# A change to a kernel

A Trainium2 kernel in raw Bass. Each change is traced through the code before it is run; then its result is given, and at the end why.

## The inputs

From the reference program:

~~~python
D_MODEL = 1024
BATCH = 1
SEQ = 256
DEPTH = 2
CHUNK = 64
N_MIXERS = 2
GLA_HEADS = 4
GLA_DK = D_MODEL // 2
GLA_DV = D_MODEL
GLA_DK_HEAD = GLA_DK // GLA_HEADS
GLA_DV_HEAD = GLA_DV // GLA_HEADS
GLA_GATE_RANK = 16
GLA_GATE_TAU = 16.0
GLA_IN_WIDTH = 2 * GLA_DK + 2 * GLA_DV + GLA_GATE_RANK
ATT_HEADS = 16
ATT_HEAD_DIM = D_MODEL // ATT_HEADS
LEFT_CHUNKS = 8
BAND = (LEFT_CHUNKS + 1) * CHUNK
MAX_REL = 128
N_REL = 2 * MAX_REL + 1
D_FF = 4 * D_MODEL
DEEPNORM_ALPHA = (2.0 * DEPTH) ** 0.25
DEEPNORM_BETA = (8.0 * DEPTH) ** -0.25
LN_EPS = 1e-5
RMS_EPS = 1e-6
NEG_INF = -1e30
N_GLA_LAYERS = (DEPTH + 1) // 2
N_ATT_LAYERS = DEPTH // 2
DEPTH_2 = 1
POOL_WIDTH = D_MODEL // 2
POOL_GROUPS = 4
POOL_GROUP_DIM = POOL_WIDTH // POOL_GROUPS
POOL_WINDOWS = (2, 4, 8, 16)
N_HEADS = 8
HEAD_DIM = 64
ATTN_WIDTH = N_HEADS * HEAD_DIM
ROT_DIM = HEAD_DIM // 4
ROPE_THETA = 500000.0
IDX_HEADS = 8
IDX_DIM = 64
TOPK_MAX = 256
Q_BLOCK = 128
N_BRANCH = 2
D_FF_2 = 2816
def setup_inputs(seed=0):
    out = dict(first_inputs(seed))
    for name, value in second_inputs(seed + 1).items():
        if name != "x":
            out[name + "_2"] = value
    return out
def setup_inputs(seed=0):
    import zlib
    import numpy as np
    out = dict(_drawn_inputs(seed))
    spreads = {}
    factors = {'gla_b_gk': 4.377,
     'gla_g_norm': 6.865,
     'att_b_in': 4.776,
     'att_rel_bias': 4.151,
     'conv_b_2': 4.264}
    for name, (base, spread) in spreads.items():
        noise = np.random.default_rng([zlib.crc32(name.encode()), seed]).standard_normal(out[name].shape)
        drawn = base * np.exp(spread * noise) if base else spread * noise
        out[name] = __import__('jax').numpy.asarray(drawn.astype(out[name].dtype))
    for name, factor in factors.items():
        out[name] = (out[name] * factor).astype(out[name].dtype)
    return out
~~~

## The kernel

This version passes the check below. Parts that the changes do not touch are left out, as marked.

~~~python
from contextlib import ExitStack
import numpy as np
import concourse.bass as bass
from concourse import mybir
F32 = mybir.dt.float32
F32R = mybir.dt.float32r
I32 = mybir.dt.int32
ACT = mybir.ActivationFunctionType
ALU = mybir.AluOpType
AX = mybir.AxisListType
P = 128
D = 1024
KT = D // P
S = 256
ST = S // P
DEPTH = 2
CHUNK = 64
NCH = S // CHUNK
GLA_H, GLA_DK, GLA_DV, GLA_RANK = 4, 128, 256, 16
ATT_H, HD = 16, 64
# ... lines 21 to 23 left out
LN_EPS, RMS_EPS = 1e-5, 1e-6
# ... lines 25 to 35 left out
N_RAW, N_SPLIT, N_ADA_RING = 4, 2, 3
# ... lines 37 to 52 left out
VEC = {}
# ... lines 54 to 58 left out
class Tok:
    def __init__(self, sem, base, loop=None, step=None):
        self.sem, self.base, self.loop, self.step = sem, base, loop, step
    def value(self, loop, i):
        if self.loop is None:
            return self.base
        step = self.step if self.step is not None else self.loop.per.get(self.sem, 0)
# ... lines 66 to 82 left out
class Queues:
# ... lines 84 to 86 left out
        self.done = {k: sem(f"{k}_done") for k in self.items}
        self.count = {}
# ... lines 89 to 94 left out
        self.count[s] = self.count.get(s, 0) + by
        return Tok(s, self.count[s], self.loop)
    def add(self, engine, make, waits, inc=None, by=1):
        flat = []
        def spread(ws):
            for w in ws:
                if isinstance(w, (list, tuple)):
                    spread(w)
                elif w is not None:
                    flat.append(w)
        spread(waits)
        s = self.done[engine] if inc is True else inc
        tok = self.token(s, by) if s is not None else None
        self.items[engine].append((make, flat, s, by, self.loop))
        return tok
    def pe(self, make, *waits, inc=None):
        return self.add("pe", make, waits, inc)
    def act(self, make, *waits, inc=True):
        return self.add("act", make, waits, inc)
    def dve(self, make, *waits, inc=True):
        return self.add("dve", make, waits, inc)
    def pool(self, make, *waits, inc=True):
        return self.add("pool", make, waits, inc)
# ... lines 118 to 129 left out
    def emit(self, name, e):
        seen = {}
        def wait(w, loop):
# ... lines 133 to 137 left out
            if seen.get(id(w.sem), 0) < v:
# ... lines 139 to 158 left out
def build(nc, weights, ada, vecs, x_in, w_gk2, rel_bias, pool_w, rope, pool_count, out):
    with ExitStack() as ctx:
        def sb(name, shape, dt=F32):
            return ctx.enter_context(nc.sbuf_tensor(name, shape, dt))
        def sem(name):
            return ctx.enter_context(nc.semaphore(name))
# ... lines 165 to 181 left out
        dev = sb("dev", [P, KT, S])
# ... lines 183 to 185 left out
        mods = [sb(f"mods{i}", [P, 48]) for i in range(DEPTH)]
# ... lines 187 to 191 left out
        minus_half = sb("minus_half", [P, ST])
        root = sb("root", [P, 2 * ST])
        rstd = sb("rstd", [P, S])
        diag = rstd[:, :].rearrange("p (t n) -> p t n", t=ST)
        ones_sq = sb("ones_sq", [P, P])
        square = sb("square", [P, KT, S])
# ... lines 198 to 200 left out
        class Arena:
            def __init__(self, tag):
                self.tag, self.at = tag, arena_at
            def __call__(self, name, shape, dt=F32):
                n = 4 * int(np.prod(shape[1:]))
                t = nc.alloc_sbuf_tensor_at(f"{self.tag}_{name}", shape, dt, offset=self.at)
# ... lines 207 to 209 left out
        ps = ctx.enter_context(nc.psum_tensor("ps", [P, 8, 512], F32))
        work = [ps[:, b, :] for b in range(2)]
        y_acc = ps[:, 2:6, :].rearrange("p a (b n) -> p (a b) n", b=2)
        mean_ps = ps[:, 6, 0:S]
        rstd_ps = ps[:, 7, S:2 * S]
# ... lines 215 to 222 left out
        def split(j):
            size = SIZES[j]
            r, h = j % N_RAW, j % N_SPLIT
            free = Tok(chunk_done, j - N_SPLIT + 1, q.loop, 4 if q.loop else None) if j >= N_SPLIT else None
            landed = at_chunk(raw_full[r], j, N_RAW, 16)
            q.add("act", lambda e: e.activation(weight_hi[h][:, 0:size], weight_raw[r][:, 0:size], ACT.Copy),
                  [landed, free], hi_full[h])
            q.add("dve", lambda e: e.tensor_tensor(weight_lo[h][:, 0:size], weight_raw[r][:, 0:size],
                                                   weight_hi[h][:, 0:size].bitcast(F32), ALU.subtract),
                  [at_chunk(hi_full[h], j, N_SPLIT, 1), free], lo_full[h])
# ... lines 233 to 238 left out
        def chunk_products(j, groups, waits=(), steps=None):
            hi_in = at_chunk(hi_full[j % N_SPLIT], j, N_SPLIT, 1)
            lo_in = at_chunk(lo_full[j % N_SPLIT], j, N_SPLIT, 1)
            first = True
            last = len(groups) - 1
            for n, (o, a, b, start, lo, extra) in enumerate(groups):
                w = list(extra)
                if first:
# ... lines 247 to 249 left out
                first = False
                pe(lambda e, o=o, a=a, b=b, start=start: e.matmul(o, a, b, start=start, stop=False,
                                                                  skip_group_check=True),
                   *w, inc=chunk_done if n == last else None)
# ... lines 254 to 256 left out
        def products(hi, lo, wide, nk, outs, m_hi, m_lo, k0=0, ready=None, fresh=True, token_major=False):
            wh, wl = (w[:, 0:nk * wide].rearrange("p (k n) -> p k n", k=nk) for w in (hi, lo))
            first, second = [], []
            seen_banks = set()
            for n, (o, bank) in enumerate(outs):
                for k in range(nk):
                    start = fresh and k == 0 and (bank not in seen_banks)
                    if token_major:
# ... lines 265 to 272 left out
                    first.append((o, tri[0][0], tri[0][1], start, 0, extra))
                    first.append((o, tri[1][0], tri[1][1], False, 0, ()))
                    second.append((o, tri[2][0], tri[2][1], False, 2 if not second else 1, ()))
                    seen_banks.add(bank)
            return first + second
        def project(evac, act_k=KT, ready=None, wide=256, token_major=False, cols=None, m=None, nk=KT):
            j, hi, lo = next_chunk()
            w = stream["bank"]
            stream["bank"] += 1
            b = w % 2
            free = None
            if w >= 2:
                free = Tok(bank_free[b], w // 2, q.loop, 2 if q.loop else None)
                if q.loop and q.uses == 2:
                    free.step = 1
            hi_m, lo_m = m if m else (act_hi, act_lo)
            width = cols if token_major and cols else S
            n_out = ST if token_major else wide // P
            outs = [(work[b][:, n * S:n * S + width], b) for n in range(n_out)]
            done = chunk_products(j, products(hi, lo, wide, nk, outs, hi_m, lo_m, ready=ready,
                                              token_major=token_major), waits=[free])
            evac(work[b].rearrange("p (n t) -> p n t", n=2), done, bank_free[b])
            return done
# ... lines 296 to 298 left out
        def y_tiles(first, n):
            return [(y_acc[:, first + i, :], 2 + (first + i) // 2) for i in range(n)]
        ada_state = {"n": 0}
        def ada_chunk(extra=()):
            n = ada_state["n"]
            ada_state["n"] += 1
            r = n % N_ADA_RING
            k = n % KT
            g = n // KT % (ADA_COLS // CW)
            a = ada_acc[:, g * CW:(g + 1) * CW]
            before = ada_state.get("tok")
            landed = Tok(ada_full[r], (n // N_ADA_RING + 1) * 16)
            if k == 0:
                t = q.add("dve", lambda e: e.tensor_scalar(a, ada_raw[r][:, :], c_act[:, 0:1], None, ALU.mult),
                          [landed, ada_state["c"], *extra], ada_used)
            else:
                t = q.add("dve", lambda e: e.scalar_tensor_tensor(out=a, in0=ada_raw[r][:, :], scalar=c_act[:, k:k + 1],
                                                                  in1=a, op0=ALU.mult, op1=ALU.add),
                          [landed, before], ada_used)
            ada_state["tok"] = t
            load_ada(n + N_ADA_RING, t)
            return t
        def mods_of(layer, g, *waits):
            first = 16 * g
            m_ps = ps[:, 7, 0:16]
            t = None
            for n in range(16):
                t = pe(lambda e, n=n: e.matmul(ps[:, 7, n:n + P], ada_acc[:, (first + n) * P:(first + n + 1) * P],
                                               ones_sq[:, :], start=True, stop=True, skip_group_check=True),
                       *((ada_state["tok"], ada_state.get("mods"), consts, waits) if n == 0 else ()),
                       inc=True if n == 15 else None)
            b = VEC["b_ada"] + 48 * layer + first
            ada_state["mods"] = dve(lambda e: e.tensor_tensor(mods[layer][:, first:first + 16], m_ps,
                                                              vec[:, b:b + 16], ALU.add), t)
            ada_state["summed"] = t
            return ada_state["mods"]
        def mod(layer, which, n=None):
            if n is None:
                return mods[layer][:, which * KT:(which + 1) * KT]
            return mods[layer][:, which * KT + n:which * KT + n + 1]
# ... lines 339 to 353 left out
        consts = [pool(lambda e: e.memset(ones_sq[:, :], 1.0)),
                  pool(lambda e: e.memset(ones_d[:, :], 1.0 / D)),
                  pool(lambda e: e.memset(minus_half[:, :], -0.5))]
        t = pool(lambda e: e.memset(ident[:, :], 0.0))
        consts.append(pool(lambda e: e.affine_select(out=ident[:, :], in_=ident[:, :], compare_op=ALU.not_equal,
                                                     fill=1.0, base=0, pattern=[[-1, P]], channel_multiplier=1), t))
        consts = consts[-1]
        ar = Arena("gla")
        g_q = ar("q", [P, GLA_H, S])
        g_k = ar("k", [P, GLA_H, S])
        g_v = ar("v", [P, ST, D])
        g_sg = ar("sg", [P, KT, S])
        g_la = ar("la", [P, GLA_H * S])
        g_e = ar("e", [P, GLA_H * S])
        g_en = ar("en", [P, GLA_H * S])
        g_scan = g_sg[:, 0:GLA_H, :].rearrange("p h t -> p (h t)")
        g_qn = ar("qn", [P, GLA_H, S])
        g_kn = g_en[:, :].rearrange("p (h t) -> p h t", h=GLA_H)
        g_kp = g_e[:, :].rearrange("p (h t) -> p h t", h=GLA_H)
        g_dec = ar("dec", [P, GLA_H * NCH])
        g_gk = ar("gk", [P, S])
        g_w2 = ar("w2", [GLA_RANK, GLA_H * P])
# ... lines 376 to 382 stand in the diff
        t = pool(lambda e: e.memset(g_fwd[:, :], 1.0))
        pool(lambda e: e.memset(g_bwd[:, :], 1.0))
        for i in range(2):
            t = pool(lambda e, i=i: e.memset(a_at[i][:, :, :], 0.0))
        scan_v = g_scan.rearrange("p (c t) -> p c t", t=CHUNK)
        fwd_v, bwd_v = (m[:, :].rearrange("p (a t) -> p a t", a=ST) for m in (g_fwd, g_bwd))
        pool(lambda e: e.memset(scan_v[:, :, 0:1], 0.0), t)
        pool(lambda e: e.affine_select(out=fwd_v, in_=fwd_v, compare_op=ALU.is_ge, fill=0.0, base=0,
                                       pattern=[[0, ST], [1, P]], channel_multiplier=-1))
        t = pool(lambda e: e.affine_select(out=bwd_v, in_=bwd_v, compare_op=ALU.is_gt, fill=0.0, base=0,
                                           pattern=[[0, ST], [-1, P]], channel_multiplier=1))
        pool(lambda e: e.memset(fwd_v[0:CHUNK, :, CHUNK:P], 0.0), t)
        gla_consts = pool(lambda e: e.memset(bwd_v[CHUNK:P, :, 0:CHUNK], 0.0), t)
        def queue_weight_loads():
            j = 0
            while j < len(SIZES):
                run = 1
                pat = SIZES[j:j + 4]
# ... lines 401 to 423 left out
        def split_activation(src, n, hi, lo, *waits, free=()):
            h = act(lambda e: e.activation(hi, src, ACT.Copy), *waits, *free)
            return [h, dve(lambda e: e.tensor_tensor(lo, src, hi.bitcast(F32), ALU.subtract), h, *waits, *free)]
        def modulate(src, a, b, tmp, ready):
            def first(k):
                scale, bias = a(k), b(k) if b else 0.0
                how = ACT.Identity if b else ACT.Copy
                h = act(lambda e: e.activation(act_hi[:, k, :], src(k), how, bias=bias, scale=scale), ready(k))
                if k % 2:
                    t = act(lambda e: e.activation(tmp(k), src(k), how, bias=bias, scale=scale), ready(k))
                elif b:
                    t = dve(lambda e: e.tensor_scalar(tmp(k), src(k), scale, bias, ALU.mult, ALU.add), ready(k))
                else:
                    t = dve(lambda e: e.tensor_scalar(tmp(k), src(k), scale, None, ALU.mult), ready(k))
                return [h, t]
            def second(k, ht):
                return dve(lambda e: e.tensor_tensor(act_lo[:, k, :], tmp(k), act_hi[:, k, :].bitcast(F32),
                                                     ALU.subtract), ht)
            return first, second
        def pipelined(n, first, second, before=None):
            out, f = [], {}
            for k in range(n + 1):
                if k < n:
                    if before:
                        before(k)
                    f[k] = first(k)
# ... lines 450 to 472 stand in the diff
            if centre:
                for k in range(KT):
                    t = pe(lambda e, k=k: e.matmul(mean_ps, ones_d[:, :], dev[:, k, :], start=(k == 0),
                                                   stop=(k == KT - 1), skip_group_check=True),
                           z_toks[k], *(free if k == 0 else ()), inc=True if k == KT - 1 else None)
                mean_t = t
                cent = []
                for h in range(4):
                    d = dev[:, 2 * h:2 * h + 2, :]
                    cent.append(dve(lambda e, d=d: e.tensor_tensor(
                        d, d, mean_ps.unsqueeze(1).broadcast_to([P, 2, S]), ALU.subtract), mean_t))
            else:
                cent = [z_toks[2 * h:2 * h + 2] for h in range(4)]
            sq_t = []
# ... lines 487 to 494 stand in the diff
                              sq_t[k // 2], cent[k // 2])
            if u_of:
                first, second = u_of(lambda k: used[k])
                ready = pipelined(KT, first, second, before)
            else:
                ready = []
                for k in range(KT):
                    before(k)
            state["rstd_read"] = used[KT - 1]
            xs = [x_of(k, used[k]) for k in range(KT)] if x_of else []
            return ready, xs
        def residual(y_done, gate, x_toks, scale_x, free_dev):
            out_t = []
            for k in range(KT):
                if gate is None:
                    if k % 2 == 0:
                        t = dve(lambda e, k=k: e.tensor_tensor(dev[:, k:k + 2, :], y_acc[:, k:k + 2, :],
                                                               res[:, k:k + 2, :], ALU.add),
                                y_done, x_toks[k], x_toks[k + 1], *free_dev)
                    out_t.append(t)
                else:
                    out_t.append(dve(lambda e, k=k: e.scalar_tensor_tensor(
                        out=dev[:, k, :], in0=y_acc[:, k, :], scalar=gate[:, k:k + 1], in1=res[:, k, :],
                        op0=ALU.mult, op1=ALU.add), y_done, x_toks[k], *free_dev))
            return out_t
        state = {}
        def layer_norm_stage(idx, y_done, gate_t, sc, sh, next_vec_t):
            z = residual([y_done, gate_t], gate1, state["x"], ALPHA, state["dev_free"])
# ... lines 523 to 525 left out
            if sc is not None:
                t = dve(lambda e: e.scalar_tensor_tensor(out=norm_scale[:, 0, :], in0=sc, scalar=1.0, in1=lg,
                                                         op0=ALU.add, op1=ALU.mult), next_vec_t, *w)
                t1 = dve(lambda e: e.scalar_tensor_tensor(out=norm_scale[:, 1, :], in0=sc, scalar=1.0, in1=lb,
# ... lines 530 to 534 left out
                def u_of(used):
                    return modulate(lambda k: dev[:, k, :], lambda k: norm_scale[:, 0, k:k + 1],
                                    lambda k: norm_scale[:, 1, k:k + 1], lambda k: square[:, k, :],
                                    lambda k: [used(k), vt])
                def x_of(k, nt):
                    return act(lambda e: e.activation(res[:, k, :], dev[:, k, :], ACT.Identity,
                                                      bias=alpha_ln[:, 1, k:k + 1], scale=alpha_ln[:, 0, k:k + 1]),
                               nt, z[k], *vt)
                ready, xs = norm(LN_EPS, z, True, x_of, u_of, state["ps_free"])
            else:
                def x_only(k, nt):
                    return act(lambda e: e.activation(res[:, k, :], dev[:, k, :], ACT.Identity,
                                                      bias=vec[:, b0 + k:b0 + k + 1], scale=vec[:, g0 + k:g0 + k + 1]),
                               nt, z[k])
                ready, xs = norm(LN_EPS, z, True, x_only, None, state["ps_free"])
            state["x"] = xs
            state["z"] = z
            state["dev_free"] = [xs, ready, state["rstd_read"]]
            state["norm_scale_free"] = state["dev_free"]
            state["ps_free"] = state["dev_free"]
            return ready
        def rms_stage(vname, z, next_u=True):
            def u_of(used):
                return modulate(lambda k: dev[:, k, :], lambda k: v_of(vname, k), None, lambda k: square[:, k, :], used)
            def x_of(k, nt):
                return act(lambda e: e.activation(res[:, k, :], dev[:, k, :], ACT.Copy, scale=v_of(vname, k)), nt)
            ready, xs = norm(RMS_EPS, z, False, None if next_u else x_of, u_of if next_u else None, state["ps_free"])
            if next_u:
                state["dev_free"] = [ready, state["rstd_read"]]
                state["ps_free"] = state["dev_free"]
# ... lines 565 to 568 left out
        ada_state["c"] = dve(lambda e: e.tensor_tensor(c_act[:, :], c_act[:, :], vec[:, VEC["c"]:VEC["c"] + KT],
                                                       ALU.mult), t)
        for _ in range(KT):
            ada_chunk()
        for j in range(N_SPLIT):
            split(j)
        mt = mods_of(0, 0)
        t = dve(lambda e: e.tensor_scalar(norm_scale[:, 0, :], mod(0, 1), 1.0, None, ALU.add), mt)
        first, second = modulate(lambda k: res[:, k, :], lambda k: norm_scale[:, 0, k:k + 1], lambda k: mod(0, 0, k),
                                 lambda k: square[:, k, :], lambda k: [t, t_load])
        ready = pipelined(KT, first, second)
        state["x"] = [act(lambda e, k=k: e.activation(res[:, k, :], res[:, k, :], ACT.Copy, scale=ALPHA), ready[k])
                      for k in range(KT)]
        state["dev_free"], state["ps_free"] = [], []
        state["norm_scale_free"] = ready
        box = {}
        def evac_gk(b, done, s):
            box["gk"] = q.add("act", lambda e: e.activation(g_gk[:, :], b[:, 0, :], ACT.Copy), [done], s)
        project(evac_gk, wide=P, ready=ready)
        gate_ps = ps[:, 2:4, :].rearrange("p a (b n) -> p (a b) n", b=2)
        for h in range(GLA_H):
            t = pe(lambda e, h=h: e.matmul(gate_ps[:, h, :], g_w2[:, h * P:(h + 1) * P], g_gk[0:GLA_RANK, :],
                                           start=True, stop=True, skip_group_check=True),
                   box["gk"], t_w2, inc=True if h == GLA_H - 1 else None)
        la = g_la[:, :]
        zt = [dve(lambda e, h=h: e.tensor_scalar(g_la[:, h * S:(h + 1) * S], gate_ps[:, h, :], v_of("b_gk", h), None,
                                                 ALU.add), t) for h in range(GLA_H)]
        gate_read = zt[-1]
# ... lines 597 to 601 left out
        cum = dve(lambda e: e.tensor_tensor_scan(out=la, data0=g_scan, data1=g_en[:, :], initial=0.0,
                                                 op0=ALU.mult, op1=ALU.add), t, gla_consts, zt, a)
# ... lines 604 to 606 left out
        cum4 = la.rearrange("p (c t) -> p c t", t=CHUNK)
        end_t = dve(lambda e: e.tensor_tensor(g_qn[:, :, :].rearrange("p h (c t) -> p (h c) t", t=CHUNK),
                                              cum4[:, :, CHUNK - 1:CHUNK].broadcast_to([P, GLA_H * NCH, CHUNK]), cum4,
                                              ALU.subtract), cum)
        e_end = act(lambda e: e.activation(la, g_qn[:, :, :].rearrange("p h t -> p (h t)"), ACT.Exp, scale=TAU),
                    end_t, e_pos, e_neg)
        e3 = lambda m: m[:, :].rearrange("p (h t) -> p h t", h=GLA_H)
        dec_t = act(lambda e: e.activation(g_dec[:, :], g_e[:, CHUNK - 1::CHUNK], ACT.Copy), e_pos)
        def evac_to(dst, eng, scale=1.0, key=None):
            def evac(b, done, s):
                box.setdefault(key, []).append(
                    q.add("act", lambda e: e.activation(dst, b, ACT.Copy, scale=scale), [done], s) if eng == "act"
                    else q.add("dve", lambda e: e.tensor_scalar(dst, b, scale, None, ALU.mult), [done], s))
            return evac
        for n in range(2):
            project(evac_to(g_q[:, 2 * n:2 * n + 2, :], "act", GLA_DK ** -0.5, "q"))
            ada_chunk()
        for n in range(2):
            project(evac_to(g_k[:, 2 * n:2 * n + 2, :], "act", 1.0, "k"))
            ada_chunk()
        mul = lambda o, a, b: (lambda e: e.tensor_tensor(o, a, b, ALU.mult))
        qn_t = dve(mul(g_qn[:, :, :], g_q[:, :, :], e3(g_en)), box["q"], e_neg, e_end)
        qf_t = dve(mul(g_q[:, :, :], g_q[:, :, :], e3(g_e)), e_pos, qn_t)
# ... lines 630 to 646 stand in the diff
            for t in range(ST):
                c = slice(t * P, (t + 1) * P)
                pe(lambda e, t=t, c=c: e.matmul(a_ps[:, t, :], g_kn[:, h, c], g_q[:, h, c], start=True, stop=True,
                                                skip_group_check=True), kn_t, qf_t, gate_read, prev and prev["a"])
                pe(lambda e, t=t, c=c: e.matmul(a_ps[:, 2 + t, :], g_kp[:, h, c], g_qn[:, h, c], start=True,
                                                stop=True, skip_group_check=True), kp_t, qn_t)
# ... lines 653 to 677 stand in the diff
            for v in range(2):
# ... lines 679 to 686 stand in the diff
                    o_mm = pe(lambda e, v=v, c=c: e.matmul(
# ... lines 688 to 702 stand in the diff
                t = act(lambda e: e.activation(sg, b, ACT.Sigmoid), done)
# ... lines 704 to 715 stand in the diff
                       gh[k // 2]["og"], box["sg"])
        def rounded(k):
            t = gated(k)
# ... lines 719 to 725 stand in the diff
                done = accumulate(y_tiles(n * tiles, tiles), m or (act_hi, act_lo), nk=nk, wide=wide,
                                  waits=waits if n == 0 else (), ready=ready if n == 0 else None)
                if ada_n:
# ... lines 729 to 738 stand in the diff
        def up_down(tag, ready, y_read, n_blocks, n_tiles, evac_up, buffers, in_loop=None, after_first=None, after_loop=None):
            hid_hi, hid_lo = buffers
            buf = {("y", 0): None, ("y", 1): None, ("split", 0): None, ("split", 1): None}
            base_j = stream["j"]
            def up(i, block, ready=None):
                p = i % 2
                def evac(b, done, s):
                    buf[("split", p)] = evac_up(block, p, b, done, s, buf[("y", p)], buf[("split", p)])
                project(evac, ready=ready)
            def down(i, fresh=False):
                p = i % 2
                j, hi, lo = next_chunk()
                buf[("y", p)] = chunk_products(
                    j, products(hi, lo, D, n_tiles, y_tiles(0, KT), hid_hi[p], hid_lo[p], fresh=fresh),
                    waits=[buf[("split", p)], y_read if fresh else None])
                return buf[("y", p)]
            up(0, 0, ready)
            if after_first:
                after_first()
# ... lines 758 to 788 left out
        def mlp(tag, ready, y_read, in_loop=None, after_first=None, after_loop=None):
            ar = Arena(tag)
            relu_buf = [ar(f"relu{i}", [P, 2, S]) for i in range(2)]
            sq_buf = [ar(f"sq{i}", [P, 2, S]) for i in range(2)]
            hid_hi = [ar(f"hi{i}", [P, 2, S], F32R) for i in range(2)]
            hid_lo = [ar(f"lo{i}", [P, 2, S], F32R) for i in range(2)]
            free = state["arena_free"]
            def evac_up(block, p, b, done, s, y_tok, split_tok):
                r = q.add("dve", lambda e: e.tensor_scalar(relu_buf[p][:, :, :], b, 0.0, None, ALU.max),
                          [done, split_tok, free], s)
                h = act(lambda e: e.activation(hid_hi[p][:, :, :], relu_buf[p][:, :, :], ACT.Square), r, y_tok)
# ... lines 800 to 808 left out
        def ada_step(k, k_col, g, extra):
            n = ada_state["n"]
            a = ada_acc[:, g * CW:(g + 1) * CW]
            landed = Tok(ada_full[n % N_ADA_RING], (n // N_ADA_RING + 1) * 16, q.loop, 16 if q.loop else None)
            ada_state["n"] += 1
# ... lines 814 to 823 left out
        def gate_plus_one(layer, which):
            return dve(lambda e: e.tensor_scalar(gate1[:, :], mod(layer, which), 1.0, None, ALU.add),
                       ada_state["mods"], state.get("z"))
        state["arena_free"] = everything()
        gt = gate_plus_one(0, 2)
        ready = layer_norm_stage(0, y_done, gt, mod(0, 4), mod(0, 3), ada_state["mods"])
        n_groups = ADA_COLS // CW
        def ada_first():
            ada_state["g"] = [ada_step(0, None, g, ada_state["summed"]) for g in range(n_groups)]
        def ada_loop(loop):
            ada_state["after"] = ada_state["n"] + n_groups * loop.n
            for g in range(n_groups):
                lag = Lag()
                t = ada_step(1, lambda: c_act[:, bass.ds(loop.i + 1, 1)], g, [lag, ada_state["g"][g]])
                lag.bind(t)
                ada_state["g"][g] = t
        def ada_last():
            ada_state["n"] = ada_state["after"]
            for g in range(n_groups):
                ada_state["tok"] = ada_step(KT - 1, lambda: c_act[:, KT - 1:KT], g, ada_state["g"][g])
        y_done = mlp("mlp0", ready, state["z"], ada_loop, ada_first, ada_last)
        ada_state["n"] = DEPTH * ADA_CHUNKS
        gt = gate_plus_one(0, 5)
        for g in range(n_groups):
            mods_of(1, g)
        state["ps_free"] = [state["ps_free"], ada_state["mods"]]
        ready = layer_norm_stage(1, y_done, gt, mod(1, 1), mod(1, 0), ada_state["mods"])
        def attention(tag, qs, ks, vs, n_heads, bias_of, out_tile, s_sb, pt_sb, stats, free):
            h_of = {}
            s_ps = [ps[:, 2 + i, 0:3 * P] for i in range(2)]
            pt_ps = [ps[:, 4 + i, 0:3 * P].rearrange("p (a n) -> p a n", a=3) for i in range(2)]
            o_ps = [ps[:, 6 + i, 0:S] for i in range(2)]
            n_pt = len(pt_sb)
            def part(h):
                p0 = HD * (h % 2)
                return slice(p0, p0 + HD), h // 2
            def scores(h, q_tok):
                rows, n = part(h)
                sp, s = s_ps[h % 2], s_sb[h % 2]
                old = h_of.get(h - 2, {})
                pe(lambda e: e.matmul(sp[:, 0:P], qs[rows, n, 0:P], ks[rows, n, 0:P], start=True, stop=True,
                                      skip_group_check=True), q_tok, old.get("biased"), free)
                mm = pe(lambda e: e.matmul(sp[:, P:3 * P], qs[rows, n, P:S], ks[rows, n, :], start=True, stop=True,
                                           skip_group_check=True), inc=True)
                b0, b1, b_tok = bias_of(h)
                t0 = dve(lambda e: e.scalar_tensor_tensor(out=s[:, 0:P], in0=sp[:, 0:P], scalar=HD ** -0.5, in1=b0,
                                                          op0=ALU.mult, op1=ALU.add), mm, b_tok, old.get("turned"), free)
                t1 = dve(lambda e: e.scalar_tensor_tensor(out=s[:, P:3 * P], in0=sp[:, P:3 * P], scalar=HD ** -0.5,
                                                          in1=b1, op0=ALU.mult, op1=ALU.add), mm, b_tok)
                st = stats[h % 2]
                m0 = dve(lambda e: e.tensor_reduce(st[:, 0:1], s[:, 0:P], AX.X, ALU.max, negate=True), t0,
                         old.get("scaled"))
                m1 = dve(lambda e: e.tensor_reduce(st[:, 1:2], s[:, P:3 * P], AX.X, ALU.max, negate=True), t1)
                e0 = act(lambda e: e.activation(s[:, 0:P], s[:, 0:P], ACT.Exp, bias=st[:, 0:1],
                                                accum_out=st[:, 2:3]), m0)
                e1 = act(lambda e: e.activation(s[:, P:3 * P], s[:, P:3 * P], ACT.Exp, bias=st[:, 1:2],
                                                accum_out=st[:, 3:4]), m1)
                r = dve(lambda e: e.reciprocal(st[:, 4:6], st[:, 2:4]), e0, e1)
                p0 = dve(lambda e: e.tensor_scalar(s[:, 0:P], s[:, 0:P], st[:, 4:5], None, ALU.mult), r)
                p1 = dve(lambda e: e.tensor_scalar(s[:, P:3 * P], s[:, P:3 * P], st[:, 5:6], None, ALU.mult), r)
                h_of[h] = {"biased": [t0, t1], "scaled": [p0, p1]}
            def turn(h):
                s, pp = s_sb[h % 2], pt_ps[h % 2]
                old = h_of.get(h - 2, {})
                for a in range(3):
                    t = pe(lambda e, a=a: e.matmul(pp[:, a, :], s[:, a * P:(a + 1) * P], ident[:, :], is_transpose=True,
                                                   start=True, stop=True, skip_group_check=True),
                           h_of[h]["scaled"], old.get("pt"), free, inc=True if a == 2 else None)
                h_of[h]["turned"] = t
                h_of[h]["pt"] = act(lambda e: e.activation(pt_sb[h % n_pt], pp, ACT.Copy), t,
                                    h_of.get(h - n_pt, {}).get("pv"), free)
            def values(h, v_tok):
                rows, n = part(h)
                o, pt = o_ps[n % 2][rows, :], pt_sb[h % n_pt]
                vh = slice(h * HD, (h + 1) * HD)
                old = h_of.get(("out", n - 2))
                pe(lambda e: e.matmul(o[:, 0:P], vs[:, 0, vh], pt[:, 0, :], start=True, stop=False,
                                      skip_group_check=True), v_tok, h_of[h]["pt"], old, free)
                pe(lambda e: e.matmul(o[:, P:S], vs[:, 0, vh], pt[:, 1, :], start=False, stop=False,
                                      skip_group_check=True))
                h_of[h]["pv"] = t = pe(lambda e: e.matmul(o[:, P:S], vs[:, 1, vh], pt[:, 2, :], start=False, stop=True,
                                                          skip_group_check=True), inc=True)
                if h % 2:
                    h_of[("out", n)] = out_tile(n, o_ps[n % 2], [t, h_of[h - 1]["pv"]])
                    return h_of[("out", n)]
            return scores, turn, values
        ar = Arena("att")
        at_q, at_k = ar("q", [P, KT, S]), ar("k", [P, KT, S])
        at_v = ar("v", [P, ST, D])
# ... lines 913 to 917 left out
        at_st = [ar(f"st{i}", [P, 8]) for i in range(2)]
        arena_free = state["arena_free"]
        masked = []
        box = {}
        def load_bias(h, free):
# ... lines 923 to 980 left out
        ready = layer_norm_stage(2, y_done, gt, mod(1, 4), mod(1, 3), ada_state["mods"])
# ... lines 982 to 986 left out
        ready, _ = rms_stage("norm_mix", z)
        ar = Arena("mix")
# ... lines 989 to 1016 left out
        box = {}
# ... lines 1018 to 1039 left out
        done = chunk_products(j, groups, waits=[Tok(bank_free[b], w // 2)])
# ... lines 1041 to 1044 left out
        def rope_tiles(x, n, tok):
            rp = ps[:, 7, 0:n * S].rearrange("p (a t) -> p a t", a=n)
            mm = pe(lambda e: e.matmul(rp, rot_t, x, start=True, stop=True, skip_group_check=True), tok, t_tab,
# ... lines 1048 to 1050 left out
            t1 = dve(lambda e: e.tensor_tensor(a, x, cb, ALU.mult), tok, t_tab, rope_state["free"])
# ... lines 1052 to 1055 left out
        def evac_plain(dst, first, key, n=2):
# ... lines 1057 to 1071 left out
        def index_scores(h):
# ... lines 1073 to 1077 left out
            pe(lambda e: e.matmul(sp[:, 0:P], m_iq[rows, n, 0:P], m_ik[rows, 0:P], start=True, stop=True,
                                  skip_group_check=True), iq_t[n // 2], ik_t, old.get("relu"), m_ps_free)
            mm = pe(lambda e: e.matmul(sp[:, P:3 * P], m_iq[rows, n, P:S], m_ik[rows, :], start=True, stop=True,
                                       skip_group_check=True), inc=True)
# ... lines 1082 to 1099 left out
        for a, cols, n in ((0, slice(0, P), P), (1, slice(P, 3 * P), S)):
# ... lines 1101 to 1114 left out
        for _ in range(TOPK // 8):
# ... lines 1116 to 1215 left out
        y_free = everything()
# ... lines 1217 to 1241 left out
        ready, _ = rms_stage("norm_ffn", [[z[k], keep[k]] for k in range(KT)])
        ar = Arena("conv")
# ... lines 1244 to 1248 left out
        def evac_conv(block, p, b, done, s, y_tok, split_tok):
            def col(name, half, tap=0):
                first = VEC[name] + 2 * FT2 * tap + FT2 * half
# ... lines 1252 to 1274 left out
        _, xs = rms_stage("norm_final", z, next_u=False)
# ... lines 1276 to 1282 left out
        def _(e):
            q.emit("sp", e)
        @block.tensor
        def _(e):
            q.emit("pe", e)
        @block.scalar
        def _(e):
            q.emit("act", e)
        @block.vector
        def _(e):
            q.emit("dve", e)
        @block.gpsimd
        def _(e):
# ... lines 1296 to 1366 left out
def kernel(**inputs):
# ... lines 1368 to 1376 left out
    count = np.zeros((P, 4, 16), np.float32)
# ... lines 1378 to 1393 left out
~~~

## The check

Each version is built for the chip and then run in the instruction-level simulator with its race detector on. The run must end, and the outputs must be finite and agree with the reference within bounds. A version can fail by a data race, a semaphore race, a deadlock, NaN or inf, wrong values, a read of memory that it has not written, or a refusal by the build. The simulator fills memory that was never written with NaN and refuses most reads of bytes that still belong to an earlier tile. The race detector takes semaphore waits and drains, with what follows from them, as order. Queue order serves between TensorE's matmuls and transposes, except in the row-tile case below; on another engine it does not order a compute instruction's write after an earlier compute instruction's read, whatever the distance. It also counts as data races, when nothing orders them, two engines on one PSUM bank and 32-partition quadrant, reads included; two matmuls from different row tiles of one tiling mode into one bank and quadrant; and two Pool instructions in which different Q7 cores both read or both write the same 16 partitions, the cores being counted from each operand's start partition. A wait on an engine's compute instruction covers its earlier compute instructions. Most reads of SBUF or PSUM bytes last written under another tensor's name are refused, padding included.

## Change 1, to the kernel above

~~~diff
--- before.py
+++ after.py
@@ -376,7 +376,6 @@
         g_fwd = ar("fwd", [P, ST * P])
         g_bwd = ar("bwd", [P, ST * P])
         a_at = [ar(f"a{i}", [P, ST, P]) for i in range(2)]
-        g_ket = ar("ket", [P, ST, P])
         g_st = ar("st", [P, 3, GLA_DV])
         t_w2 = q.add("sp", lambda e: e.dma_start(g_w2[:, :], w_gk2), [], w2_in, 16)
         pool(lambda e: e.memset(g_scan, 1.0))
@@ -450,23 +449,25 @@
                 if k:
                     out.append([f[k - 1], second(k - 1, f[k - 1])])
             return out
-        def inverse_root(tiles, toks, count, eps_value, free, bank_free_toks=()):
+        def root_sums(tiles, toks, count, eps_value, free):
             n = len(tiles)
             for t in range(ST):
                 for k in range(n):
                     mm = pe(lambda e, k=k, t=t: e.matmul(ps[:, 7, t * P:(t + 1) * P], tiles[k][:, t * P:(t + 1) * P],
                                                          ones_sq[:, :], start=(k == 0 and t == 0), stop=(k == n - 1),
                                                          skip_group_check=True),
-                            toks[k] if t == 0 else None, free if k == t == 0 else None,
+                            toks[k] if t == 0 else None, (free, state.get("mean_sq")) if k == t == 0 else None,
                             inc=True if (t, k) == (ST - 1, n - 1) else None)
             m = dve(lambda e: e.tensor_scalar(root[:, 0:ST], ps[:, 7, 0:ST * P:P], 1.0 / count, eps_value, ALU.mult,
                                               ALU.add), mm, state.get("root"))
             p = pool(lambda e: e.tensor_tensor(root[:, 2:2 + ST], root[:, 0:ST], minus_half[:, :], ALU.pow), m, consts)
             dg = [dve(lambda e, t=t: e.tensor_scalar(diag[:, t, :], ident[:, :], root[:, 2 + t:3 + t], None, ALU.mult),
                       p, state.get("diag"), state.get("rstd_free")) for t in range(ST)]
-            state["root"] = dg
-            state["diag"] = pe(lambda e: e.matmul(rstd_ps, ones_sq[:, :], rstd[:, :],
-                                                  start=True, stop=True, skip_group_check=True), dg, inc=True)
+            state["root"], state["mean_sq"] = dg, m
+            return mm, dg
+        def root_spread(dst, dg, free=None):
+            state["diag"] = pe(lambda e: e.matmul(dst, ones_sq[:, :], rstd[:, :], start=True, stop=True,
+                                                  skip_group_check=True), dg, free, inc=True)
             return state["diag"]
         def norm(eps_value, z_toks, centre, x_of, u_of, free):
             t = None
@@ -487,8 +488,9 @@
             for h in range(4):
                 sq_t.append(act(lambda e, h=h: e.activation(square[:, 2 * h:2 * h + 2, :], dev[:, 2 * h:2 * h + 2, :],
                                                             ACT.Square), cent[h], *free))
-            r = inverse_root([square[:, k, :] for k in range(KT)], [sq_t[k // 2] for k in range(KT)], D,
-                             eps_value, free)
+            _, dg = root_sums([square[:, k, :] for k in range(KT)], [sq_t[k // 2] for k in range(KT)], D,
+                              eps_value, free)
+            r = root_spread(rstd_ps, dg)
             used = {}
             def before(k):
                 used[k] = dve(lambda e, k=k: e.tensor_tensor(dev[:, k, :], dev[:, k, :], rstd_ps, ALU.mult), r,
@@ -630,17 +632,16 @@
         kn_t = dve(mul(g_kn, g_k[:, :, :], e3(g_en)), box["k"], e_neg, qn_t)
         kp_t = dve(mul(g_kp, g_k[:, :, :], e3(g_e)), e_pos, qf_t, dec_t)
         ke_t = dve(mul(g_k[:, :, :], g_k[:, :, :], e3(g_la)), e_end, kn_t, kp_t)
-        for n in range(4):
-            def evac_v(b, done, s, n=n):
-                box.setdefault("v", []).append(
-                    q.add("act", lambda e: e.activation(g_v[:, :, n * 256:(n + 1) * 256], b, ACT.Copy), [done], s))
-            project(evac_v, token_major=True, cols=256)
-            ada_chunk()
         a_ps = ps[:, 2, :].rearrange("p (a t) -> p a t", a=4)
         ket_ps = ps[:, 3, 0:2 * P].rearrange("p (a t) -> p a t", a=2)
+        head_root_ps = ps[:, 3, 2 * P:4 * P]
         u_ps = ps[:, 4:6, :].rearrange("p a (b n) -> p (a b) n", b=2)
         o_ps = ps[:, 6, :].rearrange("p (v t) -> p v t", v=2)
         U_AT = (0, 2, 1)
+        as_pair = lambda m: m.rearrange("p (a t) -> p a t", a=ST)
+        a_of = [a_at[0][:, :, :], a_at[1][:, :, :], as_pair(square[:, 6, :]), as_pair(square[:, 7, :])]
+        ket_of = [as_pair(square[:, 2 + h, :]) for h in range(GLA_H)]
+        a_zero = [None, None] + [pool(lambda e, h=h: e.memset(square[:, 4 + h, :], 0.0), ready) for h in (2, 3)]
         gh = {}
         def gla_scores(h):
             prev = gh.get(h - 1)
@@ -653,25 +654,27 @@
             for t in range(ST):
                 c = slice(t * P, (t + 1) * P)
                 sc = pe(lambda e, t=t, c=c: e.matmul(ket_ps[:, t, :], g_k[:, h, c], ident[:, :], is_transpose=True,
-                                                     start=True, stop=True, skip_group_check=True)
-                        , ke_t, consts, prev and prev["ket"], inc=True if t else None)
-            A = a_at[h % 2]
-            w = gh[h - 2]["o_mm"] if h >= 2 else None
-            t = dve(lambda e: e.copy_predicated(A[:, :, :], fwd_v.bitcast(I32), a_ps[:, 0:2, :]), sc, gla_consts, w)
-            a2 = dve(lambda e: e.copy_predicated(A[:, :, :], bwd_v.bitcast(I32), a_ps[:, 2:4, :]), t)
-            ket = act(lambda e: e.activation(g_ket[:, :, :], ket_ps, ACT.Copy), sc, prev and prev["u"])
-            for c in range(NCH - 1):
+                                                     start=True, stop=True, skip_group_check=True),
+                        ke_t, consts, prev and prev["ket"], inc=True if t else None)
+            A = a_of[h]
+            t = dve(lambda e: e.copy_predicated(A, fwd_v.bitcast(I32), a_ps[:, 0:2, :]), sc, gla_consts, a_zero[h])
+            a2 = dve(lambda e: e.copy_predicated(A, bwd_v.bitcast(I32), a_ps[:, 2:4, :]), t)
+            ket = act(lambda e: e.activation(ket_of[h], ket_ps, ACT.Copy), sc, ready)
+            gh[h] = {"a": a2, "ket": ket}
+        def gla_states(h):
+            prev = gh.get(h - 1)
+            for c in (0, 2, 1):
                 p0 = CHUNK * (c % 2)
-                u = pe(lambda e, c=c, p0=p0: e.matmul(u_ps[:, U_AT[c], :], g_ket[p0:p0 + CHUNK, c // 2, :],
+                u = pe(lambda e, c=c, p0=p0: e.matmul(u_ps[:, U_AT[c], :], ket_of[h][p0:p0 + CHUNK, c // 2, :],
                                                       g_v[p0:p0 + CHUNK, c // 2, h * GLA_DV:(h + 1) * GLA_DV],
                                                       start=True, stop=True, skip_group_check=True),
-                       ket, box["v"], prev and prev["st"], inc=True if c == NCH - 2 else None)
+                       gh[h]["ket"], box["v"], prev and prev["st"], gate_read, inc=True if c == 1 else None)
             st = act(lambda e: e.activation(g_st[:, 0, :], u_ps[:, 0, :], ACT.Copy), u, prev and prev["o_mm"])
             for c in (1, 2):
                 st = dve(lambda e, c=c: e.scalar_tensor_tensor(
                     out=g_st[:, c, :], in0=g_st[:, c - 1, :], scalar=g_dec[:, h * NCH + c:h * NCH + c + 1],
                     in1=u_ps[:, U_AT[c], :], op0=ALU.mult, op1=ALU.add), st, dec_t, u, prev and prev["o_mm"])
-            gh[h] = {"a": a2, "ket": ket, "u": u, "st": st}
+            gh[h]["st"] = st
         def gla_out(h):
             prev = gh.get(h - 1)
             first = True
@@ -679,8 +682,8 @@
                 for t in range(ST):
                     vs = slice(h * GLA_DV + v * P, h * GLA_DV + (v + 1) * P)
                     pe(lambda e, v=v, t=t, vs=vs, first=first: e.matmul(
-                        o_ps[:, v, t * P:(t + 1) * P], g_v[:, t, vs], a_at[h % 2][:, t, :], start=first, stop=False,
-                        skip_group_check=True), gh[h]["a"], prev and prev["og"])
+                        o_ps[:, v, t * P:(t + 1) * P], g_v[:, t, vs], a_of[h][:, t, :], start=first, stop=False,
+                        skip_group_check=True), gh[h]["a"], prev and prev["o"])
                     first = False
             for v in range(2):
                 for c in range(1, NCH):
@@ -688,15 +691,26 @@
                         o_ps[:, v, c * CHUNK:(c + 1) * CHUNK], g_st[:, c - 1, v * P:(v + 1) * P],
                         g_q[:, h, c * CHUNK:(c + 1) * CHUNK], start=False, stop=False, skip_group_check=True),
                         gh[h]["st"], inc=True if (v, c) == (1, NCH - 1) else None)
-            sq = act(lambda e: e.activation(square[:, 0:2, :], o_ps, ACT.Square), o_mm, prev and prev["ms"],
-                     ready)
-            ms = inverse_root([square[:, v, :] for v in range(2)], [sq, sq], GLA_DV, RMS_EPS,
-                              [prev and prev["r1"], ada_state["mods"], gate_read])
-            r1 = act(lambda e: e.activation(rstd[:, :], rstd_ps, ACT.Copy), ms, prev and prev["og"])
-            og = dve(lambda e: e.tensor_tensor(dev[:, 2 * h:2 * h + 2, :], o_ps,
-                                               rstd[:, :].unsqueeze(1).broadcast_to([P, 2, S]), ALU.mult), r1)
-            state["rstd_free"] = og
-            gh[h].update(o_mm=o_mm, ms=ms, r1=r1, og=og)
+            o = act(lambda e: e.activation(dev[:, 2 * h:2 * h + 2, :], o_ps, ACT.Copy), o_mm)
+            sq = act(lambda e: e.activation(square[:, 0:2, :], dev[:, 2 * h:2 * h + 2, :], ACT.Square), o,
+                     prev and prev["ms"], ready)
+            gh[h].update(o_mm=o_mm, o=o, sq=sq)
+        def gla_sums(h):
+            gh[h]["ms"], gh[h]["dg"] = root_sums([square[:, v, :] for v in range(2)], [gh[h]["sq"]] * 2, GLA_DV,
+                                                 RMS_EPS, [ada_state["mods"], gate_read])
+        def gla_norm(h):
+            prev = gh.get(h - 1)
+            r = root_spread(head_root_ps, gh[h]["dg"], [prev and prev["og"], gh[GLA_H - 1]["ket"]])
+            gh[h]["og"] = dve(lambda e: e.tensor_tensor(
+                dev[:, 2 * h:2 * h + 2, :], dev[:, 2 * h:2 * h + 2, :],
+                head_root_ps.unsqueeze(1).broadcast_to([P, 2, S]), ALU.mult), r, gh[h]["sq"])
+        for n in range(4):
+            def evac_v(b, done, s, n=n):
+                box.setdefault("v", []).append(
+                    q.add("act", lambda e: e.activation(g_v[:, :, n * 256:(n + 1) * 256], b, ACT.Copy), [done], s))
+            project(evac_v, token_major=True, cols=256)
+            gla_scores(n)
+            ada_chunk()
         def evac_g(n):
             def evac(b, done, s):
                 sg = g_sg[:, 2 * n:2 * n + 2, :]
@@ -704,12 +718,21 @@
                 box.setdefault("sg", []).append(
                     q.add("dve", lambda e: e.tensor_tensor(sg, sg, b, ALU.mult), [t, done], s))
             return evac
+        gla_states(0)
         for h in range(GLA_H):
-            gla_scores(h)
             project(evac_g(h))
+            if h >= 1:
+                gla_sums(h - 1)
+            gla_out(h)
+            if h + 1 < GLA_H:
+                gla_states(h + 1)
+            if h >= 2:
+                gla_norm(h - 2)
             ada_chunk()
-            gla_out(h)
         in_done = Tok(chunk_done, stream["j"])
+        gla_norm(GLA_H - 2)
+        gla_sums(GLA_H - 1)
+        gla_norm(GLA_H - 1)
         def gated(k):
             return dve(lambda e: e.scalar_tensor_tensor(out=dev[:, k, :], in0=dev[:, k, :], scalar=v_of("g_norm", k),
                                                         in1=g_sg[:, k, :], op0=ALU.mult, op1=ALU.mult),
@@ -719,7 +742,7 @@
             return [t, act(lambda e: e.activation(act_hi[:, k, :], dev[:, k, :], ACT.Copy), t, in_done)]
         out_ready = pipelined(KT, rounded, lambda k, ht: dve(lambda e: e.tensor_tensor(
             act_lo[:, k, :], dev[:, k, :], act_hi[:, k, :].bitcast(F32), ALU.subtract), ht, in_done))
-        y_free = [gh[GLA_H - 1]["st"], gh[GLA_H - 1]["a"], gh[GLA_H - 1]["ket"]]
+        y_free = [gh[GLA_H - 1]["st"], gh[GLA_H - 1]["a"], gh[GLA_H - 1]["og"]]
         def out_projection(ready, ada_n=0, m=None, nk=KT, wide=256, waits=()):
             tiles = wide // P
             for n in range(KT // tiles):
@@ -729,10 +752,10 @@
                     ada_chunk()
             return done
         y_done = out_projection(out_ready, ada_n=1, waits=y_free)
-        mods_of(0, 1, gh[GLA_H - 1]["r1"])
+        mods_of(0, 1, state["mean_sq"])
         mods_of(0, 2)
         state["dev_free"] = out_ready
-        state["ps_free"] = [gh[GLA_H - 1]["og"], gh[GLA_H - 1]["r1"], ada_state["mods"], state["dev_free"]]
+        state["ps_free"] = [gh[GLA_H - 1]["og"], gh[GLA_H - 1]["o"], ada_state["mods"], state["dev_free"]]
         def everything():
             return [Tok(q.done[k], q.count[q.done[k]]) for k in ("act", "dve", "pe", "pool")
                     if q.count.get(q.done[k])] + [Tok(chunk_done, stream["j"])]
~~~

### Trace

1. Hunks in order.
 - The arena tile `g_ket` goes; the tile after it, `g_st`, moves down.
 - `inverse_root` becomes `root_sums` (bank 7 columns 0-255, `root`, then `diag`, which is `rstd`) and `root_spread` (a matmul reading `rstd` into a given destination). The sums gain a wait on `state["mean_sq"]`.
 - `norm` calls both in turn with `rstd_ps`.
 - The v projection moves below. `head_root_ps` is bank 3 columns 256-511. `a_of` and `ket_of` use slices of `square`, with two Pool memsets.
 - `gla_scores` loses its update part to `gla_states`, with c order (0, 2, 1).
 - `gla_out` copies o to `dev` on ACT and squares from `dev`. `gla_sums` and `gla_norm` are new.
 - The head loop is staggered: sums at h-1, norm at h-2.
 - `y_free`, the `mods_of` wait and `ps_free` name new tokens.

2. `square` slices. Slots 0-1 hold the squares, `ket_of` takes 2, 3, 4, 5, and `a_of[2]`, `a_of[3]` take 6, 7. The memset is on `square[:, 4 + h, :]` for h = 2, 3, so 6 and 7. Could it hit the `tmp(k)` data of the first `modulate`? Both the memsets and the ket copies wait on `ready`, which holds every `second(k)` token, the last readers of `tmp(k)`. `copy_predicated` waits on `a_zero[h]`. Heads 0 and 1 use `a_at`, zeroed by Pool before `gla_consts`, which is also waited on. Four heads now have four distinct tiles, so the dropped `w` wait on `gh[h - 2]["o_mm"]` has nothing left to protect.

3. Scores placed in the v loop. Bank 2 is written by PE after `prev["a"]` (a2, which follows t on DVE through a wait), and bank 3 after `prev["ket"]`. The first head waits on `gate_read`, so the DVE reads of `gate_ps` in banks 2-3 are over. Operands come from `kn_t`, `qf_t`, `kp_t`, `qn_t` and `ke_t`, all emitted earlier. The work banks are 0 and 1, disjoint from these. Nothing opens here.

4. `gla_states`. `U_AT` = (0, 2, 1): c = 0 and c = 2 both use rows 0-63 and go to slots 0 and 1, bank 4. c = 1 uses rows 64-127 and goes to slot 2, bank 5. No bank takes two row tiles inside a head, and the next head waits on `prev["st"]`. `g_st` rewrites wait on `prev["o_mm"]`, which is set because `gla_out(h)` is emitted before `gla_states(h + 1)`. `box["v"]` is complete before `gla_states(0)`.

5. `gla_out`. PE rewrites bank 6 after `prev["o"]`, the ACT copy, now its only reader. `sq` waits on `o` and on `prev["ms"]`: is that key present? For h = 1, `gla_sums(0)` ran just before `gla_out(1)`; for h = 3, `gla_sums(2)` did. Present each time.

6. `root_sums` on bank 7. Successive calls wait on `mean_sq`, the DVE read of the previous sums; `m` waits on `state["root"]`. The sums and `root` itself are safe. The remaining shared buffer is `rstd`, one tile `[P, S]`, with `diag` a view of all of it. Every head writes the same bytes.

7. Run the head loop for `rstd`.
 - h = 0: project, out(0), states(1). No sums, no norm.
 - h = 1: sums(0) writes `diag` (dg(0)); then out(1), states(2). `h >= 2` is false, so no spread.
 - h = 2: sums(1) is emitted, then out(2), states(3), and only then norm(0).
 So dg(1) is emitted before the `root_spread` that consumes dg(0). Does a wait hold dg(1) back? It waits on `p, state.get("diag"), state.get("rstd_free")`. `state` starts as `{}`, `diag` is set only in `root_spread`, and none has been emitted yet (no `norm` precedes the GLA part in the printed lines). `rstd_free` is no longer set in the changed code. Both are None; only `p` remains.

8. Is the opposite order enforced, dg(1) before spread(0)? Spread(0) waits on `gh[0]["dg"]`, a None for prev, and `gh[3]["ket"]`, an ACT token from the v loop. PE waits between sums(1) and the spread are `gh[2]["a"]`, `gh[1]["o"]`, `gh[2]["st"]`, `gh[3]["ket"]`, `box["v"]` and `gate_read`. The DVE tokens among them (a, st(2), gate_read) were all emitted before sums(1), so none covers dg(1). The ACT token o(1) precedes it as well. The `lo_full` waits of project(2) also come before sums(1) on PE. Hence the DVE write of `rstd` by dg(1) and the PE read of `rstd` by spread(0) are unordered in either direction. The Trainium skill describes the engines as independent, with unsynchronised access to one memory a real hazard.

9. h = 3 repeats it. sums(2) gives dg(2), waiting on `state["diag"]` = spread(0). norm(1) follows and its spread waits on dg(1) and og(0), both before dg(2) on DVE. Unordered again. If dg(1) lands first, head 0 is scaled by head 1's roots, a finite wrong value.

10. The tail. norm(2) waits on og(1), emitted after dg(2) on DVE, so it sees its own diagonal. sums(3) waits on that spread; norm(3) waits on dg(3). Clean.

11. Remaining places. Bank 3's `head_root_ps` is written after the last ket copy and after `prev["og"]`; `y_free` carries the last og before `y_acc` reuses the bank. `og` writes `dev` after `sq` read it. `mods_of(0, 1, state["mean_sq"])` follows the last bank-7 read. In `norm` the spread directly follows its sums. Removing a tile only frees arena space, and the new operands are fp32 SBUF or PSUM on engines that may use them.

12. Weighing: the single `rstd` diagonal is overwritten a head early, with no wait between dg(1) and spread(0). The missing order holds on every schedule, whereas wrong values depend on which side lands first and are compared only at the end. The forecast is a data race on `rstd`, first between sums(1) and norm(0).

Verdict before the run: it fails with a data race (chance of passing: 4 in 100).

### Result

The version failed with a data race.

~~~text
RaceCondition: Single-core race (core 0)
WRITE(rstd) without proper synchronization with prior op READ(rstd) which is PE instruction #647, but this WRITE is only synchronized with PE instructions through #633.
Prior Instruction I-1029 :  PE Matmult out=[dt.float32@ps_set+1792:[[4096, 128], [1, 256]]] in=[dt.float32@rstd_set:[[256, 128], [1, 256]], dt.float32@ones_sq_set:[[128, 128], [1, 128]]] start_tensor_calc=True stop_tensor_calc=True tile_size=(128, 128) tile_position=(0, 0)  update:S[pe_done]++1
Current Instruction I-7499 : DVE TensorScalarPtr wait:S[pool_done]>=19 out=[dt.float32@rstd_set:[[256, 128], [1, 128]]] in=[dt.float32@ident_set:[[128, 128], [1, 128]], dt.float32@root_set+2:[[4, 128], [1, 1]]] op0=AluOpType.mult reverse0=False op1=AluOpType.bypass reverse1=False apply_transpose=False is_tensor_scalar_addr=False is_scalar_tensor_tensor=False is_tensor_tensor_scan=False negate_second_output=False  update:S[dve_done]++1
~~~

## Trying a fix

Steps 7 to 9 found it. The READ, PE #647, writes `ps` offset 1792 = 3 * 512 + 256, `head_root_ps`; the WRITE, I-7499, is a `diag` write ordered only through PE #633. Each `gla_norm` must precede the next `gla_sums`, so that `state["diag"]` names the pending spread.

~~~diff
--- before.py
+++ after.py
@@ -722,4 +722,6 @@
         for h in range(GLA_H):
             project(evac_g(h))
+            if h >= 2:
+                gla_norm(h - 2)
             if h >= 1:
                 gla_sums(h - 1)
@@ -727,6 +729,4 @@
             if h + 1 < GLA_H:
                 gla_states(h + 1)
-            if h >= 2:
-                gla_norm(h - 2)
             ada_chunk()
         in_done = Tok(chunk_done, stream["j"])
~~~

Sums and norms now alternate for heads 0 to 3, so dg(1), dg(2) and dg(3) each wait on the spread before them through `state["diag"]`. Every token that the moved calls need is emitted earlier, bank 3 keeps its waits on the last ket copy and on `prev["og"]`, and no space is added. The remaining risk is a second race hidden by the first, perhaps around the new Pool memsets; it looks small. Chance of passing: 88 in 100.

The patched version passed the check.

The run confirms that the alternating order removes the race and that no second fault is reported; on a chip the patched version was not run. The fault is cured: each `dg` now waits on the spread that reads the diagonal it overwrites, and for heads 0 and 1 the norm still comes a trip after the sums. Given up is the place of the spread behind the trip's `gla_sums`, `gla_out` and `gla_states` in the PE queue. "Each `gla_norm` must precede the next `gla_sums`" is too strong: with two alternating diagonals the next fill would not touch the one that the pending spread reads.

## Why change 1 failed

Deciding rule, from the code: a wait taken from `state.get("diag")` names the spread stored when that line is emitted, not one emitted later. Between DVE and PE the check takes as order only semaphore waits and drains, with what follows from them. In the original kernel each head's spread directly followed its `dg`, and `rstd_free` guarded the copy.

A chip is exposed too: the Trainium skill's architecture page has engines run independently, synchronised only by semaphores. Head 0 could take head 1's roots (not run).

The trace in hindsight. The forecast of a data race was right. Step 7 decided it by running the loop in emission order; step 8 then showed that no PE wait orders the pair the other way. The message bears them out: spread(0) is the 14th PE instruction after the last matmul of sums(1). The second pair, in step 9, was not reported; its gap would be 11, with no `gla_states` at h = 3. The patched version has neither pair. Step 7 limited itself to printed lines for the absence of an earlier `norm`.

To carry over. When a helper that fills and consumes a shared buffer is split and its halves are staggered over a loop, list the emission order by trip and check that, when the next fill is emitted, the stored "last reader" token already names the reader of the contents about to be overwritten, or that another wait orders the two. It is not enough that a token exists: in step 9 dg(2) waits on spread(0) and still races with spread(1).
